# A change to a kernel

A Trainium2 kernel in raw Bass. Each change is traced through the code before it is run; then its result is given, and at the end why.

## The inputs

From the reference program:

~~~python
D_MODEL = 1024
BATCH = 1
SEQ = 512
DEPTH = 1
HEAD_DIM = 64
ATTN_GROUPS = ((128, 1), (512, 4), (2048, 16))
HEADS_PER_GROUP = 4
N_ATTN_HEADS = HEADS_PER_GROUP * len(ATTN_GROUPS)
ATTN_WIDTH = N_ATTN_HEADS * HEAD_DIM
ATTN_OUT_WIDTH = HEADS_PER_GROUP * HEAD_DIM
CONV_WIDTH = D_MODEL
CONV_K = 3
N_BUCKETS = 32
MAX_DISTANCE = 2048
N_EXPERTS = 32
TOP_K = 4
D_EXPERT = D_MODEL
SWIGLU_LIMIT = 7.0
SWIGLU_ALPHA = 1.702
MOE_BLOCK = 128
EPS = 1e-6
IN_SPLITS = (CONV_WIDTH, CONV_WIDTH, CONV_WIDTH, ATTN_WIDTH, ATTN_WIDTH, ATTN_WIDTH, D_MODEL, D_MODEL)
IN_WIDTH = sum(IN_SPLITS)
IN_CUTS = tuple(int(c) for c in np.cumsum(IN_SPLITS)[:-1])
kernel_name = "hybrid_gated_conv_dilated_attn_moe"
_drawn_inputs = setup_inputs
def setup_inputs(seed: int = 0) -> dict:
    key = jax.random.key(seed)
    ks = jax.random.split(key, 20)
    f32 = jnp.float32
    nrm = lambda k, shape, scale: jax.random.normal(k, shape, f32) * scale
    return {
        "x": nrm(ks[0], (BATCH, SEQ, D_MODEL), 1.0),
        "norm1_g": 1.0 + nrm(ks[1], (DEPTH, D_MODEL), 0.01),
        "w_in": nrm(ks[2], (DEPTH, D_MODEL, IN_WIDTH), D_MODEL ** -0.5),
        "q_norm_g": 1.0 + nrm(ks[3], (DEPTH, HEAD_DIM), 0.01),
        "k_norm_g": 1.0 + nrm(ks[4], (DEPTH, HEAD_DIM), 0.01),
        "rel_bias": nrm(ks[5], (N_BUCKETS, N_ATTN_HEADS), 0.1),
        "conv_w": nrm(ks[6], (DEPTH, CONV_K, CONV_WIDTH), CONV_K ** -0.5),
        "w_branch_conv": nrm(ks[7], (DEPTH, CONV_WIDTH, D_MODEL), CONV_WIDTH ** -0.5),
        "w_branch_attn": nrm(ks[8], (DEPTH, ATTN_OUT_WIDTH, D_MODEL), ATTN_OUT_WIDTH ** -0.5),
        "w_out": nrm(ks[9], (DEPTH, D_MODEL, D_MODEL), D_MODEL ** -0.5),
        "norm2_g": 1.0 + nrm(ks[10], (DEPTH, D_MODEL), 0.01),
        "w_router": nrm(ks[11], (DEPTH, D_MODEL, N_EXPERTS), D_MODEL ** -0.5),
        "b_router": nrm(ks[12], (DEPTH, N_EXPERTS), 0.01),
        "w_gate_up": nrm(ks[13], (DEPTH, N_EXPERTS, D_MODEL, 2 * D_EXPERT), D_MODEL ** -0.5),
        "b_gate_up": nrm(ks[14], (DEPTH, N_EXPERTS, 2 * D_EXPERT), 0.01),
        "w_down": nrm(ks[15], (DEPTH, N_EXPERTS, D_EXPERT, D_MODEL), D_EXPERT ** -0.5),
        "b_down": nrm(ks[16], (DEPTH, N_EXPERTS, D_MODEL), 0.01),
    }
def setup_inputs(seed=0):
    import zlib
    import numpy as np
    out = dict(_drawn_inputs(seed))
    spreads = {}
    factors = {'q_norm_g': 6.342, 'k_norm_g': 8.0, 'rel_bias': 2.986, 'b_gate_up': 8.0, 'b_down': 8.0}
    for name, (base, spread) in spreads.items():
        noise = np.random.default_rng([zlib.crc32(name.encode()), seed]).standard_normal(out[name].shape)
        drawn = base * np.exp(spread * noise) if base else spread * noise
        out[name] = __import__('jax').numpy.asarray(drawn.astype(out[name].dtype))
    for name, factor in factors.items():
        out[name] = (out[name] * factor).astype(out[name].dtype)
    return out
~~~

## The kernel

This version passes the check below. Parts that the changes do not touch are left out, as marked.

~~~python
import math
from contextlib import ExitStack
import numpy as np
import concourse.bass as bass
from concourse import mybir
F32 = mybir.dt.float32
F32R = mybir.dt.float32r
BF16 = mybir.dt.bfloat16
U32 = mybir.dt.uint32
ALU = mybir.AluOpType
ACT = mybir.ActivationFunctionType
AX = mybir.AxisListType
P = 128
D = 1024
S = 512
NB = S // P
KD = D // P
DH = 64
HPG = 4
NG = 3
NH = HPG * NG
QT = NH * DH // P
AW = NH * DH
# ... lines 24 to 32 left out
NSH = 2 * NB - 1
VEC = 2 * P
MAXOVER = S * TOPK // (P + 1)
# ... lines 36 to 38 left out
RAW = 3
# ... lines 40 to 44 left out
C_ID, C_TRI, C_BLK, C_ONE, C_IOTA = 0, 128, 256, 384, 512
# ... lines 46 to 49 left out
def constants():
# ... lines 51 to 54 left out
    c[:, C_BLK:C_BLK + P] = (p[:, None] // DH == p[None, :] // DH) / DH
# ... lines 56 to 62 left out
    c[:, C_SPARE] = S + p
# ... lines 64 to 86 left out
    for i in range(1, 4):
        order += [("gc", i), ("wbc", i)]
    order += [("ga", i) for i in range(4)]
    order += [("wo", i) for i in range(4)]
    return order
CHUNKS = weight_chunks()
NF = len(CHUNKS)
# ... lines 94 to 99 stand in the diff
    steps, unit = [], 0
    def units(n):
        nonlocal unit
        for _ in range(n):
            steps.append(("unit", unit))
            unit += 1
    for c in range(6):
        units(1)
        if c:
            steps.extend([("ss", 2 * c - 2), ("ss", 2 * c - 1)])
        units(1)
    units(1)
    steps.extend([("ss", 10), ("ss", 11)])
# ... lines 113 to 128 stand in the diff
def tile_events():
    ev = [("xT", k, k, "dve") for k in range(KD)]
    t = 0
    for kind, n in STEPS:
        if kind == "ss":
            ev.append(("ss", n, 4 + n % 4 if n < 10 else n % 2, "act"))
# ... lines 135 to 143 left out
        else:
            eng = {"cc": "act", "gc": "act", "ga": "act"}.get(name, "dve")
            ev += [(name, 2 * i + m, (t + m) % 4, eng) for m in range(2)]
            t += 2
    return ev
EVENTS = tile_events()
EV = {(kind, i): n for n, (kind, i, _, _) in enumerate(EVENTS)}
FREED = []
for _kind, _i, _bank, _eng in EVENTS:
    FREED.append((_eng, 1 + sum(e == _eng for e, _ in FREED)))
# ... lines 154 to 158 left out
for _n, _e in enumerate(EVENTS):
    BEFORE.append(max((m for m in range(_n) if EVENTS[m][2] == _e[2]), default=None))
def hybrid_block(nc, x, norm1_g, w_in, q_norm_g, k_norm_g, rel_bias, conv_w, w_branch_conv,
# ... lines 162 to 164 left out
    with ctx:
# ... lines 166 to 170 left out
        h2_dram = nc.dram_tensor("expert_inputs", (S, D), F32, kind="Internal").ap()
        slot_dram = nc.dram_tensor("slot_records", (P * NCOL, 2), U32, kind="Internal").ap()
        ps = ctx.enter_context(nc.psum_tensor("ps", [P, 8, 512], F32))
        cst = sb("cst", [P, C_END])
        small = sb("small", [P, 34 + KD])
        stat = sb("stat", [P, 32 + 4 * NB])
# ... lines 177 to 185 left out
        zT = sb("zT", [P, 2, KD, S], F32R)
        oT = sb("oT", [P, 2, 2, S], F32R)
        r1 = sb("r1", [P, 4 * D])
        r2 = sb("r2", [P, 6 * D])
        r3 = sb("r3", [P, 9 * 512])
        work = sb("work", [P, 4 * D])
        with nc.sbuf_tensor("hT", [P, 2, KD, S], F32R) as hT:
# ... lines 193 to 195 left out
        ident = cst[:, C_ID:C_ID + P]
        ones = cst[:, C_ONE:C_ONE + P]
        xin = r1[:, :].rearrange("p (b d) -> p b d", b=NB)
        v_sb = r1[:, 0:NB * AW].rearrange("p (b d) -> p b d", b=NB)
        t1 = r1[:, :].rearrange("p (k s) -> p k s", k=KD)
        h2 = xin
        xs = r1[:, 0:D]
        ysb = r1[:, D:2 * D]
        bdn = r1[:, 2 * D:3 * D]
        gT = r1[:, 3 * D:3 * D + P]
        qk = r2[:, :].rearrange("p (j s) -> p j s", j=2 * QT)
        ya = r2[:, 0:4 * D].rearrange("p (k s) -> p k s", k=KD)
        x2 = r2[:, 0:4 * D].rearrange("p (b d) -> p b d", b=NB)
        bk_sb = r2[0:BUCKETS + 1, 0:(NSH + 2) * VEC]
        vec_sb = r2[0:NH, (NSH + 2) * VEC:2 * (NSH + 2) * VEC]
        g2b = r2[:, 4 * D:5 * D]
        tail = r2[:, 4 * D:6 * D]
# ... lines 213 to 232 left out
        tb1 = r3[:, 0:HPG * NSH * P].rearrange("p (h n) -> p h n", h=HPG)
        tb23 = r3[:, HPG * NSH * P:].rearrange("p (h g n) -> p h g n", h=HPG, g=2)
        bpart = r3[0:3 * NE, 0:D].bitcast(BF16)
        braw = r3[0:3 * NE, D:3 * D]
        btmp = r3[0:3 * NE, 3 * D:4 * D].bitcast(BF16)
        lgT = r3[0:NE, D + MAXBLK * P // 2:D + MAXBLK * P // 2 + S]
# ... lines 239 to 246 stand in the diff
        act = work[:, 0:1024].rearrange("p (m n) -> p m n", m=2)
        g1b, u1b, sgb = work[:, 1024:1536], work[:, 1536:2048], work[:, 2048:2560]
        hot = work[:, 2560:3584].rearrange("p (e b n) -> p e b n", e=2, b=NB)
        byexp = work[:, 0:512].rearrange("p (b k e) -> p b k e", b=NB, k=TOPK)
        byoff = work[:, 512:1024].rearrange("p (b k e) -> p b k e", b=NB, k=TOPK)
        ov1 = work[:, 3072:3072 + MAXOVER * NE].rearrange("p (j e) -> p j e", e=NE)
        ov2 = work[:, 3584:3584 + MAXOVER * NE].rearrange("p (j e) -> p j e", e=NE)
        xTh, xTl = xT[:, 0:KD], xT[:, KD:2 * KD]
        aT = oT[:, :, :, :].rearrange("p a b (c n) -> p (a b c) n", n=P)
# ... lines 256 to 278 left out
        freed = {"act": sem("freed_act"), "dve": sem("freed_dve")}
        hi_ok = sem("hi_ok")
        squares_ok = sem("squares_ok")
        scores_pe, logits_ok, negmax_ok, exp_ok, recip_ok, probs_ok = [
            sem(n) for n in ("scores_pe", "logits_ok", "negmax_ok", "exp_ok", "recip_ok", "probs_ok")]
        probsT_pe, probsT_a, probsT_d = [sem(n) for n in ("probsT_pe", "probsT_a", "probsT_d")]
        values_pe, oT_hi, oT_lo = [sem(n) for n in ("values_pe", "oT_hi", "oT_lo")]
# ... lines 286 to 333 left out
        out_v = out[0:S].rearrange("(i b) d -> i b d", b=NB)
        h2_v = h2_dram.rearrange("(i b) d -> i b d", b=NB)
        def front_source(c):
            name, i = CHUNKS[c]
            cols = slice(256 * i, 256 * i + 256)
# ... lines 339 to 369 left out
        def toeplitz(head, g):
            v0 = 0 if g == 0 else NSH + g - 1
            nv = NSH if g == 0 else 1
            base = vec_dram[head:head + 1, VEC * v0:VEC * v0 + 1]
# ... lines 374 to 376 left out
        def _(sp):
# ... lines 378 to 387 left out
            for half in range(2):
                sp.dma_start(stage[32:33, DH * half:DH * half + DH], q_norm_g).then_inc(st_in, 16)
                sp.dma_start(stage[33:34, DH * half:DH * half + DH], k_norm_g).then_inc(st_in, 16)
            def load_front(c):
                if c >= RAW:
                    sp.wait_ge(split_lo, 2 * (c - RAW) + 2)
                dst = raw[:, c % RAW, :].rearrange("p (k n) -> p k n", k=2 if CHUNKS[c][0] == "wba" else KD)
                sp.dma_start(dst, front_source(c)).then_inc(rawin[c % RAW], 16)
# ... lines 396 to 398 left out
            sp.dma_start(vec_dram, vec_sb).then_inc(vec_out, 16)
            sp.wait_ge(vec_out, 16)
            for h in range(HPG):
                sp.dma_start(tb1[:, h, :].rearrange("p (v n) -> p v n", n=P), toeplitz(h, 0)).then_inc(tb_in, 16)
                for g in (1, 2):
                    sp.dma_start(tb23[:, h, g - 1:g, :], toeplitz(HPG * g + h, g)).then_inc(tb_in, 16)
# ... lines 405 to 411 stand in the diff
                    sp.wait_ge(merged_ok, KD)
                    for b in range(NB):
                        sp.dma_start(x2[:, b, :], x_v[:, b, :]).then_inc(x2_in, 16)
                    sp.dma_start(g2b, bass.AP(
                        norm2_g.tensor, norm2_g.offset, [[0, P], [1, D]])).then_inc(g2_in, 16)
                    sp.dma_start(wr_sb, w_router[0].rearrange("(k p) e -> p k e", p=P)).then_inc(wr_in, 16)
                    sp.dma_start(br_sb, bass.AP(b_router.tensor, b_router.offset, [[0, P], [1, NE]])).then_inc(wr_in, 16)
            def load_expert(g, c, e, first=False, what=None):
                dst, slot, _ = expert_raw(g, c)
# ... lines 421 to 423 left out
                if c < 8:
                    half, k0 = c // 4, 2 * (c % 4)
                    src = w_gate_up[0][bass.ds(e, 1)].rearrange("o (p k) (s n) -> p (o k s) n", p=P, s=2)[
                        :, 2 * k0:2 * k0 + 4, 512 * half:512 * half + 512]
                    dst = dst.rearrange("p (a n) -> p a n", a=4)
                else:
                    half, k0 = (c - 8) // 2, 2 * (c % 2)
                    src = w_down[0][bass.ds(e, 1)].rearrange("o (h p k) n -> p (o h) k n", h=2, p=P)[
                        :, half, k0:k0 + 2, :]
                    dst = dst.rearrange("p (k n) -> p k n", k=2)
                sp.dma_start(dst, src).then_inc(xraw_in[slot], 16)
# ... lines 435 to 465 left out
        def _(pe):
            def bank_free(ev):
                before = BEFORE[ev]
                if before is not None:
                    eng, n = FREED[before]
                    pe.wait_ge(freed[eng], n)
            def three(dst, a_hi, a_lo, b_hi, b_lo, start, stop):
                pe.matmul(dst, a_hi, b_hi, start=start, stop=False)
                pe.matmul(dst, a_hi, b_lo, start=False, stop=False)
                return pe.matmul(dst, a_lo, b_hi, start=False, stop=stop)
# ... lines 476 to 484 left out
            pe.transpose(ps[:, 7, 0:34 + KD], stage, ident[0:34 + KD, 0:34 + KD]).then_inc(pe_small, 1)
# ... lines 486 to 489 left out
            for k in range(KD):
                for b in range(NB):
                    last = pe.transpose(ps[:, k, P * b:P * b + P], xin[:, b, P * k:P * k + P], ident)
                last.then_inc(done, 1)
            def unit(n, tiles=(0, 1)):
                name, i = CHUNKS[n // 2]
                if 0 in tiles:
                    pe.wait_ge(split_lo, n + 1)
                wh, wl = w_hi[:, n % UN, :], w_lo[:, n % UN, :]
                h = n % 2
# ... lines 500 to 506 stand in the diff
                        c = slice(P * m, P * m + P)
                        for k in range(2):
                            last = three(ps[:, EVENTS[ev][2], :], wh[:, k, c], wl[:, k, c],
                                         oT[:, 0, k, :], oT[:, 1, k, :], k == 0, k == 1)
                    return last
                wh = wh.rearrange("p (k n) -> p k n", k=4)
                wl = wl.rearrange("p (k n) -> p k n", k=4)
                if name in ("v", "wo"):
                    src = hT if name == "v" else zT
                    for b in range(NB):
                        ev = EV[(name, 4 * i + b)]
                        if h == 0:
                            bank_free(ev)
                        for k in range(4):
# ... lines 521 to 523 left out
                            c = slice(P * b, P * b + P)
                            last = three(ps[:, EVENTS[ev][2], 0:256], src[:, 0, kk, c], src[:, 1, kk, c],
                                         wh[:, k, :], wl[:, k, :], kk == 0, kk == KD - 1)
                    return last
                src = zT if name == "wbc" else hT
                for m in tiles:
                    ev = EV[(name, 2 * i + m)]
                    if h == 0:
                        bank_free(ev)
                    for k in range(4):
                        kk = 4 * h + k
                        if m == 0:
                            pe.wait_ge(z_lo if name == "wbc" else freed["dve"], kk + 1)
                        c = slice(P * m, P * m + P)
                        last = three(ps[:, EVENTS[ev][2], :], wh[:, k, c], wl[:, k, c],
                                     src[:, 0, kk, :], src[:, 1, kk, :], kk == 0, kk == KD - 1)
                return last
            def square_sums(j):
                ev = EV[("ss", j)]
                bank_free(ev)
# ... lines 544 to 584 stand in the diff
                    unit(n, (1,) if ("half", n) in STEPS else (0, 1)).then_inc(used, 1)
                elif kind == "half":
                    unit(n, (0,))
                elif kind == "ss":
                    square_sums(n)
                elif kind == "S":
                    scores(n)
                elif kind == "T":
                    turn(n)
                elif kind == "PV":
                    values(n)
            pe.wait_ge(freed["dve"], FREED[EV[("wo", 4 * NB - 1)]][1])
            for k in range(KD):
                for b in range(NB):
                    last = pe.transpose(ps[:, k, P * b:P * b + P], x2[:, b, P * k:P * k + P], ident)
# ... lines 600 to 610 left out
            for b in range(NB):
                last = pe.transpose(ps[:, 1, NE * b:NE * b + NE], lgT[:, P * b:P * b + P], ident[0:NE, 0:NE])
# ... lines 613 to 634 left out
            pe.matmul(ps[:, 3, NE:2 * NE], nb_all, ident[0:NE, 0:NE], start=False, stop=True).then_inc(offsets_pe, 1)
            def turn_rows(half):
                for k in range(4):
                    last = pe.transpose(ps[:, bk_T + half, P * k:P * k + P],
                                        xs[:, 4 * half + k::KD], ident)
                last.then_inc(turned_pe, 1)
            def turn_act(half):
                for k in range(4):
                    last = pe.transpose(ps[:, bk_T + half, P * k:P * k + P], act[:, half, k::4], ident)
# ... lines 644 to 650 left out
            def gate_up(g, j):
                half, k = divmod(j, 8)
# ... lines 653 to 655 left out
                if k == 0:
                    for s in range(2):
                        pe.matmul(ps[:, base + s, :], sel[:, bass.ds(g, 1), :],
                                  bpart[:, D * s + 512 * half:D * s + 512 * half + 512],
# ... lines 660 to 684 left out
            for j in range(16):
                gate_up(0, j)
                if j == 3:
                    pe.wait_ge(gates_ok, 1)
                    pe.transpose(ps[:, bk_D, 0:P], gmat.rearrange("p b e -> p (b e)"), ident).then_inc(gT_pe, 1)
# ... lines 690 to 729 left out
        def _(sc):
            def split(n):
# ... lines 732 to 734 left out
                nc.scalar.activation(packed(w_hi, n), raw_unit(n, (n // 2) % RAW), ACT.Copy).then_inc(split_hi, 1)
            sc.wait_ge(eps_ok, 1)
            nc.scalar.activation(stat[:, 30:31], stat[:, 31:32], ACT.Sqrt)
            for b in range(NB):
# ... lines 739 to 741 left out
                nc.scalar.activation(work[:, 0:D] if b % 2 == 0 else work[:, D:2 * D], xin[:, b, :], ACT.Square,
                                     accum_out=stat[:, b:b + 1]).then_inc(ssq, 1)
            sc.wait_ge(ssq, NB)
            nc.scalar.activation(stat[:, 4:8], stat[:, 0:4], ACT.Sqrt, scale=1.0 / D,
                                 bias=stat[:, 31:32]).then_inc(rstd_s, 1)
            for j in range(5):
                w = min(512, (NSH + 2) * VEC - 512 * j)
                sc.wait_ge(pe_vec, j + 1)
                nc.scalar.activation(vec_sb[:, 512 * j:512 * j + w], ps[0:NH, j, 0:w], ACT.Copy).then_inc(vec_rd, 1)
# ... lines 751 to 753 left out
            for k in range(KD):
                sc.wait_ge(done, DONE[("xT", k)])
                nc.scalar.activation(hT[:, 0, k, :], ps[:, k, :], ACT.Copy, scale=small[:, k:k + 1]).then_inc(hi_ok, 1)
            for kind, n in STEPS:
                if kind == "unit":
                    if n + AHEAD < UF:
                        split(n + AHEAD)
                    name, i = CHUNKS[n // 2]
                    if name == "wba":
                        for m in range(4):
# ... lines 764 to 770 stand in the diff
                        continue
                    if name == "wo" and i == 3:
                        nc.scalar.activation(stat[:, 30:31], stat[:, 31:32], ACT.Sqrt)
                    if name == "wo":
                        for b in range(NB):
                            if i == 0 and b == 0:
                                sc.wait_ge(merged_lo, KD)
                            sc.wait_ge(freed["dve"], FREED[EV[("wo", NB * i + b)]][1])
                            if i or b:
                                sc.wait_ge(ssq, NB + NB * i + b)
                            nc.scalar.activation(work[:, 0:256], x2[:, b, 256 * i:256 * i + 256], ACT.Square,
                                                 accum_out=stat[:, 32 + NB * b + i:33 + NB * b + i]).then_inc(ssq, 1)
                        continue
                    for m in range(2):
                        t = 2 * i + m
                        if name in ("q", "k"):
                            j = t + (QT if name == "k" else 0)
                            ev = EV[(name, t)]
# ... lines 789 to 793 left out
                        if name == "cc":
                            ev = EV[(name, t)]
                            sc.wait_ge(used, n + 1)
                            if t == 0:
                                sc.wait_ge(freed["dve"], FREED[EV[("k", QT - 1)]][1])
                            if t >= 2:
                                sc.wait_ge(conv_ok, t - 1)
                            nc.scalar.activation(cu[:, m, :], ps[:, EVENTS[ev][2], :],
                                                 ACT.Copy).then_inc(freed["act"], 1)
                        if name == "cb":
                            sc.wait_ge(freed["dve"], FREED[EV[(name, t)]][1])
                            nc.scalar.activation(zT[:, 0, t, :], yv[:, m, :], ACT.Copy).then_inc(z_hi, 1)
                        if name in ("gc", "ga"):
                            ev = EV[(name, t)]
# ... lines 808 to 810 left out
                            elif name == "gc":
                                sc.wait_ge(freed["dve"], FREED[EV[("wbc", t - 2)]][1])
                            elif t < 2:
                                sc.wait_ge(freed["dve"], FREED[EV[("wbc", KD - 1)]][1])
                            else:
                                sc.wait_ge(merged_lo, t - 1)
                            nc.scalar.activation(cu[:, m, :], ps[:, EVENTS[ev][2], :],
                                                 ACT.Sigmoid).then_inc(freed["act"], 1)
                        if name == "ga":
                            sc.wait_ge(merged_ok, t + 1)
                            nc.scalar.activation(zT[:, 0, t, :], cu[:, m, :], ACT.Copy).then_inc(merged_hi, 1)
                elif kind == "ss":
                    ev = EV[("ss", n)]
                    sc.wait_ge(done, DONE[("ss", n)])
                    if n >= 2:
                        j = n - 2
                        sc.wait_ge(freed["dve"], FREED[EV[("q", j) if j < QT else ("k", j - QT)]][1])
                    nc.scalar.activation(cu[:, n % 2, :], ps[:, EVENTS[ev][2], :], ACT.Sqrt,
# ... lines 829 to 846 stand in the diff
                sc.wait_ge(xraw_in[slot], 16 * nth)
                sc.wait_ge(used, unit_base(g) + (2 * c - XUN + 2))
                nc.scalar.activation(expert_pair(0, c), chunk, ACT.Copy).then_inc(split_hi, 2)
            sc.wait_ge(sum_ok, 1)
            nc.scalar.activation(stat[:, 16:20], stat[:, 12:16], ACT.Sqrt, scale=1.0 / D,
                                 bias=stat[:, 31:32]).then_inc(rstd_s, 1)
            for k in range(0, KD, 2):
                sc.wait_ge(h2T_pe, k + 1)
                nc.scalar.activation(h2T[:, k, :], ps[:, k, :], ACT.Copy,
                                     scale=small[:, 34 + k:35 + k]).then_inc(h2T_a, 1)
# ... lines 857 to 860 left out
            nc.scalar.activation(lgT, ps[0:NE, 0, :], ACT.Copy).then_inc(logitsT_ok, 1)
            sc.wait_ge(top4_ok, 1)
            nc.scalar.activation(gate, gate, ACT.Exp).then_inc(gate_exp_ok, 1)
            for c in range(3, XUN // 2):
                split_expert(0, c)
            for half in range(2):
                sc.wait_ge(turned_pe, 2 + half)
                nc.scalar.activation(xTh[:, 4 * half:4 * half + 4, :],
                                     ps[:, bk_T + half, :].rearrange("p (k n) -> p k n", n=P),
                                     ACT.Copy).then_inc(turned_hi, 1)
            sc.wait_ge(blocks_ok, 2)
            nblk = sc.value_load(ublk[0:1, NCOL:NCOL + 1], min_val=NE, max_val=MAXBLK)
            def turned(g, which, dst, bank):
                sc.wait_ge(turned_pe, tile(g, which))
                nc.scalar.activation(dst, ps[:, bank, :].rearrange("p (k n) -> p k n", n=P),
                                     ACT.Copy).then_inc(turned_hi, 1)
            def sigmoid(g, half):
                sc.wait_ge(used, unit_base(g) + (8 * half + 8))
                nc.scalar.activation(g1b, ps[:, bk_A + 2 * half, :], ACT.Relu, scale=-1.0,
                                     bias=stat[:, 24:25]).then_inc(gate_clamped, 1)
                sc.wait_ge(gate_clamped, 2 * g + half + 1)
                sc.wait_ge(act_ok, 2 * g + half + 1)
                nc.scalar.activation(sgb, g1b, ACT.Sigmoid, scale=-ALPHA,
                                     bias=stat[:, 25:26]).then_inc(sigmoid_ok, 1)
            def store_y(g, units, stored):
# ... lines 886 to 888 left out
                for s in range(2):
                    nc.scalar.activation(ysb[:, 512 * s:512 * s + 512], ps[:, bk_D + s, :],
                                         ACT.Copy, scale=uix[:, 2:3].bitcast(F32)).then_inc(y_ok, 1)
# ... lines 892 to 923 left out
        def _(ve):
            links = [0]
            def link(ins):
                links[0] += 1
                ins.then_inc(chain, 1)
                ve.wait_ge(chain, links[0])
# ... lines 930 to 935 left out
            nc.vector.memset(stat[:, 31:32], EPS).then_inc(eps_ok, 1)
# ... lines 937 to 945 left out
            nc.vector.tensor_scalar(small[:, 32:33], small[:, 32:33], DH ** -0.5, None, ALU.mult).then_inc(small_rd, 1)
            ve.wait_ge(rstd_s, 1)
            link(nc.vector.reciprocal(stat[:, 4:8], stat[:, 4:8]))
            for b in range(NB):
                nc.vector.tensor_scalar(xin[:, b, :], xin[:, b, :], stat[:, 4 + b:5 + b], None,
                                        ALU.mult).then_inc(xn_ok, 1)
# ... lines 952 to 954 left out
            for k in range(KD):
                ve.wait_ge(hi_ok, k + 1)
                nc.vector.scalar_tensor_tensor(hT[:, 1, k, :], ps[:, k, :], small[:, k:k + 1],
                                               hT[:, 0, k, :].bitcast(F32), ALU.mult,
                                               ALU.subtract).then_inc(freed["dve"], 1)
            def convolve(m, t):
                u, y = cu[:, m, :], yv[:, m, :]
                tap = [small[:, 8 + KD * i + t:9 + KD * i + t] for i in range(3)]
                link(nc.vector.tensor_scalar(y, u, tap[2], None, ALU.mult))
                def add(dst, src, w):
                    link(nc.vector.scalar_tensor_tensor(dst, src, w, dst, ALU.mult, ALU.add))
                add(y[:, P:S], u[:, 0:S - P], tap[1])
                add(y[:, 1:P], u[:, S - P:S - 1], tap[1])
                add(y[:, 2 * P:S], u[:, 0:S - 2 * P], tap[0])
                y2, u2 = [a.rearrange("p (b n) -> p b n", b=NB) for a in (y, u)]
                nc.vector.scalar_tensor_tensor(y2[:, 0:2, 1:P], u2[:, 2:4, 0:P - 1], tap[0], y2[:, 0:2, 1:P],
                                               ALU.mult, ALU.add).then_inc(conv_ok, 1)
            for kind, n in STEPS:
                if kind == "unit":
# ... lines 974 to 980 left out
                    if name in ("v", "wo"):
                        for b in range(NB):
                            ev = EV[(name, NB * i + b)]
                            ve.wait_ge(used, n + 1)
                            src = ps[:, EVENTS[ev][2], 0:256]
                            if name == "v":
                                nc.vector.tensor_copy(v_sb[:, b, 256 * i:256 * i + 256], src).then_inc(freed["dve"], 1)
                            else:
                                dst = x2[:, b, 256 * i:256 * i + 256]
# ... lines 990 to 992 left out
                                nc.vector.tensor_tensor(dst, src, dst, ALU.add).then_inc(freed["dve"], 1)
                        continue
                    for m in range(2):
                        t = 2 * i + m
                        if name == "cx":
                            ev = EV[(name, t)]
                            ve.wait_ge(freed["act"], FREED[EV[("cc", t)]][1])
                            ve.wait_ge(used, n + 1)
                            nc.vector.tensor_tensor(cu[:, m, :], cu[:, m, :], ps[:, EVENTS[ev][2], :],
                                                    ALU.mult).then_inc(freed["dve"], 1)
                        if name == "cx" and m == 1:
                            ve.wait_ge(freed["dve"], FREED[ev][1])
# ... lines 1005 to 1007 left out
                        if name == "cb":
                            ev = EV[(name, t)]
                            ve.wait_ge(used, n + 1)
                            ve.wait_ge(conv_ok, t + 1)
                            nc.vector.tensor_tensor(yv[:, m, :], yv[:, m, :], ps[:, EVENTS[ev][2], :],
                                                    ALU.mult).then_inc(freed["dve"], 1)
                            ve.wait_ge(z_hi, t + 1)
                            nc.vector.tensor_tensor(zT[:, 1, t, :], yv[:, m, :], zT[:, 0, t, :].bitcast(F32),
                                                    ALU.subtract).then_inc(z_lo, 1)
                        if name == "wbc":
                            ev = EV[(name, t)]
# ... lines 1019 to 1025 stand in the diff
                            ve.wait_ge(freed["act"], FREED[EV[("ga", t)]][1])
                            link(nc.vector.tensor_tensor(cu[:, m, :], cu[:, m, :], ya[:, t, :], ALU.mult))
                            nc.vector.tensor_tensor(cu[:, m, :], cu[:, m, :], t1[:, t, :], ALU.add).then_inc(merged_ok, 1)
                            ve.wait_ge(merged_hi, t + 1)
                            nc.vector.tensor_tensor(zT[:, 1, t, :], cu[:, m, :], zT[:, 0, t, :].bitcast(F32),
                                                    ALU.subtract).then_inc(merged_lo, 1)
                elif kind == "ss":
                    j = n
                    proj = EV[("q", j) if j < QT else ("k", j - QT)]
                    ve.wait_ge(freed["act"], FREED[EV[("ss", j)]][1])
                    link(nc.vector.reciprocal(cu[:, j % 2, :], cu[:, j % 2, :]))
                    if j == 0:
                        ve.wait_ge(vec_out, 16)
                    g = small[:, 32:33] if j < QT else small[:, 33:34]
                    dst, a, b = [t.rearrange("p (b n) -> p b n", b=NB) for t in (
                        qk[:, j, :], ps[:, EVENTS[proj][2], :], cu[:, j % 2, :])]
                    if j < QT:
# ... lines 1043 to 1072 stand in the diff
                ve.wait_ge(split_hi, unit_base(g) + (2 * c + 2))
                nc.vector.tensor_tensor(expert_pair(1, c), chunk, expert_pair(0, c).bitcast(F32),
                                        ALU.subtract).then_inc(split_lo, 2)
            ve.wait_ge(ssq, NB + 4 * NB)
            nc.vector.tensor_reduce(stat[:, 12:16], stat[:, 32:32 + 4 * NB].rearrange("p (b i) -> p b i", b=NB),
                                    AX.X, ALU.add).then_inc(sum_ok, 1)
            def half_turned(k):
                ve.wait_ge(h2T_pe, k + 1)
                nc.vector.tensor_scalar(h2T[:, k, :], ps[:, k, :], small[:, 34 + k:35 + k], None,
                                        ALU.mult).then_inc(h2T_d, 1)
            half_turned(1)
            ve.wait_ge(rstd_s, 2)
            nc.vector.reciprocal(stat[:, 16:20], stat[:, 16:20]).then_inc(rstd2_ok, 1)
# ... lines 1086 to 1089 left out
            for b in range(NB):
                nc.vector.scalar_tensor_tensor(h2[:, b, :], x2[:, b, :], stat[:, 16 + b:17 + b], g2b,
                                               ALU.mult, ALU.mult).then_inc(h2_ok, 1)
            split_expert(0, 0)
            ve.wait_ge(logit_rows_pe, 1)
            for b in range(NB):
                last = nc.vector.scalar_tensor_tensor(lgt[:, b, :], ps[:, 1, NE * b:NE * b + NE],
                                                      stat[:, 16 + b:17 + b], br_sb, ALU.mult, ALU.add)
# ... lines 1098 to 1101 left out
            link(nc.vector.tensor_scalar(idxf[:, :, 0:TOPK], idx8[:, :, 0:TOPK], 1.0, None, ALU.add))
# ... lines 1103 to 1109 left out
            nc.vector.tensor_reduce(msk, ohk.rearrange("p b k e -> p b e k"), AX.X, ALU.add).then_inc(chosen_ok, 1)
            ve.wait_ge(ranks_pe, 1)
            ve.wait_ge(chosen_ok, 1)
            link(nc.vector.scalar_tensor_tensor(sg1, ps[:, 1, 0:P].rearrange("p (b e) -> p b e", b=NB), 1.0, msk,
                                                ALU.add, ALU.mult))
            def gates():
                ve.wait_ge(gate_exp_ok, 1)
                link(nc.vector.tensor_reduce(stat[:, 20:24], gate, AX.X, ALU.add))
                link(nc.vector.reciprocal(stat[:, 20:24], stat[:, 20:24]))
                link(nc.vector.tensor_tensor(gate, gate, stat[:, 20:24].unsqueeze(2).to_broadcast([P, NB, TOPK]),
                                             ALU.mult))
                nc.vector.tensor_copy(rec[:, :, 1].bitcast(F32).rearrange("p (b k) -> p b k", b=NB),
                                      gate).then_inc(records_ok, 1)
            def gates_by_expert():
                for b in range(NB):
                    last = nc.vector.tensor_tensor(ohk[:, b], ohk[:, b],
                                                   gate[:, b, :].unsqueeze(2).to_broadcast([P, TOPK, NE]), ALU.mult)
                link(last)
                nc.vector.tensor_reduce(gmat, ohk.rearrange("p b k e -> p b e k"), AX.X, ALU.add).then_inc(gates_ok, 1)
            def place_records():
                for b in range(NB):
                    last = nc.vector.tensor_tensor(byoff[:, b], ohk[:, b],
                                                   off32.unsqueeze(1).to_broadcast([P, TOPK, NE]), ALU.mult)
                link(last)
                link(nc.vector.tensor_reduce(o16, byoff.rearrange("p b k e -> p (b k) e"), AX.X, ALU.add))
# ... lines 1135 to 1140 left out
                link(nc.vector.scalar_tensor_tensor(o16, o16, float(NE + 1), q16[:, 0, :], ALU.add, ALU.mult))
                link(nc.vector.tensor_tensor(o16v, o16v, e16, ALU.add))
                link(nc.vector.tensor_tensor(q16[:, 1, :], q16[:, 1, :], q16[:, 2, :], ALU.add))
                link(nc.vector.tensor_tensor(o16, o16, q16[:, 1, :], ALU.add))
                link(nc.vector.tensor_tensor(q16[:, 1, :], q16[:, 1, :], q16[:, 0, :], ALU.add))
                link(nc.vector.scalar_tensor_tensor(r16, q16[:, 1, :], -float(P), r16, ALU.mult, ALU.add))
                link(nc.vector.scalar_tensor_tensor(o16, r16, float(NCOL), o16, ALU.mult, ALU.add))
                nc.vector.tensor_scalar(record_at[:, :], o16, -float(NCOL + 1), None, ALU.add).then_inc(places_ok, 1)
# ... lines 1149 to 1157 left out
            nc.vector.tensor_tensor(nbk[:, 3:4], nbk[:, 0:1], nbk[:, 2:3], ALU.add).then_inc(blocks_ok, 1)
            ve.wait_ge(turned_pe, 1)
            ve.wait_ge(ix_set, 1)
            nc.vector.tensor_scalar(uix[:, 0:4:3], ps[:, bk_T, 0:2], float(OUT_OF_RANGE), None,
                                    ALU.add).then_inc(turned_read, 1)
# ... lines 1163 to 1173 left out
            nc.vector.tensor_scalar(ublk[:, NCOL:NCOL + 1], ps[:, 3, 2 * NE - 1:2 * NE], float(NE), None,
                                    ALU.add).then_inc(blocks_ok, 1)
            for half in range(2):
                ve.wait_ge(turned_hi, half + 1)
                dst = xTl[:, 4 * half:4 * half + 4, :]
# ... lines 1179 to 1191 left out
            def activate(g, half):
                ve.wait_ge(sigmoid_ok, 2 * g + (half + 1))
                nc.vector.scalar_tensor_tensor(sgb, ps[:, bk_A + 2 * half, :], LIMIT, sgb, ALU.min,
                                               ALU.mult).then_inc(gate_up_ok, 1)
# ... lines 1196 to 1198 left out
                nc.vector.scalar_tensor_tensor(act[:, half, :], u1b, 1.0, sgb, ALU.add,
                                               ALU.mult).then_inc(act_ok, 1)
# ... lines 1201 to 1205 left out
            def add_down_bias(n):
                ve.wait_ge(down_bias_pe, n + 1)
                cols = slice(512 * n, 512 * n + 512)
                nc.vector.tensor_tensor(x2[:, :, cols], x2[:, :, cols], ps[:, bk_D:bk_D + NB, :],
                                        ALU.add).then_inc(x2_biased, 1)
# ... lines 1211 to 1252 left out
        def _(gp):
            links = [0]
            def link(ins):
                links[0] += 1
                ins.then_inc(pchain, 1)
                gp.wait_ge(pchain, links[0])
# ... lines 1259 to 1275 left out
            last_token = gp.to_reg(S - 1)
# ... lines 1277 to 1299 left out
            over = slice(NE, MAXBLK)
            def total(dst, src):
                w = NE
                while w > 2:
                    w //= 2
                    link(nc.gpsimd.tensor_tensor(src[:, :, 0:w], src[:, :, 0:w], src[:, :, w:2 * w], ALU.add))
                link(nc.gpsimd.tensor_tensor(dst, src[:, :, 0], src[:, :, 1], ALU.add))
            def over_experts():
# ... lines 1308 to 1311 left out
                link(nc.gpsimd.tensor_tensor(ov1, ov1, ov2, ALU.mult))
                link(nc.gpsimd.tensor_tensor(ov2, ov1, erow, ALU.mult))
# ... lines 1314 to 1316 left out
            def over_selectors():
                link(nc.gpsimd.tensor_scalar(sel[:, over, :], eb[0:3 * NE, over].unsqueeze(2).to_broadcast(
                    [3 * NE, MAXOVER, P]), cst[0:3 * NE, C_RMOD:C_RMOD + 1], None, ALU.is_equal))
                link(nc.gpsimd.tensor_scalar(eb, eb, 1.0, -1.0, ALU.max, ALU.add))
# ... lines 1321 to 1325 left out
            def gather_next(g):
                gp.wait_ge(turned_pe, tile(g, BEGIN))
                nc.gpsimd.tensor_copy(uix[:, 0:1], slots[:, bass.ds(g + 3, 1), 0]).then_inc(column_ok, 1)
                gp.wait_ge(column_ok, g)
                gp.sem_inc(gp_step, 1)
                gather()
            def scatter(g, earlier, outputs):
# ... lines 1333 to 1335 left out
                gp.wait_ge(y_ok, outputs)
                gp.wait_ge(row_column_ok, g)
                gp.sem_inc(gp_step, 1)
                nc.gpsimd.indirect_dma_start(
                    out=out, out_offset=bass.IndirectOffsetOnAxis(ap=uix[:, 1:2], axis=0),
                    in_=ysb, in_offset=None, compute_op=ALU.add).then_inc(y_out, 16)
            def stored(blocks):
# ... lines 1343 to 1354 stand in the diff
                g = before + 1
                scatter(g, 2 * before, 2 * before + 2)
                gather_next(g)
                stored(before)
            scatter(nblk, 2 * but_one, 2 * nblk)
            stored(but_one)
# ... lines 1361 to 1364 left out
def kernel(**inputs):
# ... lines 1366 to 1372 left out
    for name, a in given.items():
        arrays[f"in_{name}"] = a
        args.append(nc.dram_tensor(f"in_{name}", a.shape, mybir.dt.from_np(a.dtype), kind="ExternalInput").ap())
    args.append(nc.dram_tensor("out", (S + P, D), F32, kind="ExternalOutput").ap())
    hybrid_block(nc, *args)
    r = run_bass_kernel_spmd(nc, [arrays], core_ids=[0])
    return r.results[0]["out"][0:S].reshape(1, S, D)
~~~

## The check

Each version is built for the chip and then run in the instruction-level simulator with its race detector on. The run must end, and the outputs must be finite and agree with the reference within bounds. A version can fail by a data race, a semaphore race, a deadlock, NaN or inf, wrong values, a read of memory that it has not written, or a refusal by the build. The simulator fills memory that was never written with NaN and refuses most reads of bytes that still belong to an earlier tile. The race detector takes semaphore waits and drains, with what follows from them, as order. Queue order serves between TensorE's matmuls and transposes, except in the row-tile case below; on another engine it does not order a compute instruction's write after an earlier compute instruction's read, whatever the distance. It also counts as data races, when nothing orders them, two engines on one PSUM bank and 32-partition quadrant, reads included; two matmuls from different row tiles of one tiling mode into one bank and quadrant; and two Pool instructions in which different Q7 cores both read or both write the same 16 partitions, the cores being counted from each operand's start partition. A wait on an engine's compute instruction covers its earlier compute instructions. Most reads of SBUF or PSUM bytes last written under another tensor's name are refused, padding included.

## Change 1, to the kernel above

~~~diff
--- before.py
+++ after.py
@@ -94,6 +94,7 @@
 UF = 2 * NF
 CPE = 12
 UPE = 2 * CPE
+PAIRS = HPG // 2 * NB
 IN_COL = {"cb": 0, "cc": D, "cx": 2 * D, "q": 3 * D, "k": 3 * D + AW, "v": 3 * D + 2 * AW,
           "gc": 3 * D + 3 * AW, "ga": 4 * D + 3 * AW}
 def front_steps():
@@ -113,16 +114,9 @@
     units(5)
     halves = [(kind, n) for n in range(unit, unit + 24) for kind in ("half", "unit")]
     unit += 24
-    steps.extend([halves[0], ("S", 0), ("M", 0)])
-    for u in range(HPG * NB):
-        steps.extend(halves[3 * u + (u == 0):3 * u + 2])
-        if u + 1 < HPG * NB:
-            steps.append(("S", u + 1))
-        steps.append(("T", u))
-        if u + 1 < HPG * NB:
-            steps.append(("M", u + 1))
-        steps.append(halves[3 * u + 2])
-        steps.append(("PV", u))
+    for n in range(PAIRS):
+        steps.extend([("S", n), ("M", n)] + halves[6 * n:6 * n + 3] + [("T", n)])
+        steps.extend(halves[6 * n + 3:6 * n + 5] + [("PV", n), halves[6 * n + 5]])
     units(UF - unit)
     return steps
 STEPS = front_steps()
@@ -239,8 +233,9 @@
         sel = r3[0:3 * NE, D:D + MAXBLK * P // 2].bitcast(BF16).rearrange("p (g n) -> p g n", n=P)
         cu = work[:, 0:1024].rearrange("p (m s) -> p m s", m=2)
         yv = work[:, 1024:2048].rearrange("p (m s) -> p m s", m=2)
-        prob = work[:, 2048:2816]
-        pT = work[:, 2816:3584]
+        prob = work[:, 2048:3584].rearrange("p (e n) -> p e n", e=2)
+        pT = r1[:, 3 * D:4 * D].rearrange("p (e n) -> p e n", e=2)
+        pT23 = work[:, 3584:4096].rearrange("p (e n) -> p e n", e=2)
         relm = work[0:BUCKETS + 1, 3584:3584 + NH]
         stage = work[0:34 + KD, 3600:3728]
         h2T = work[:, :].rearrange("p (k s) -> p k s", k=KD)
@@ -405,7 +400,7 @@
             for c in range(RAW, NF):
                 load_front(c)
                 if CHUNKS[c] == ("gc", 1):
-                    sp.wait_ge(logits_ok, HPG * NB)
+                    sp.wait_ge(logits_ok, PAIRS)
                     for part in range(3):
                         sp.dma_start(braw[NE * part:NE * part + NE, :], b_gate_up[0]).then_inc(bias_in, 16)
                 if CHUNKS[c] == ("wo", 3):
@@ -500,7 +495,7 @@
                 if name == "wba":
                     wh = wh.rearrange("p (k n) -> p k n", k=2)
                     wl = wl.rearrange("p (k n) -> p k n", k=2)
-                    pe.wait_ge(oT_lo, HPG * NB)
+                    pe.wait_ge(oT_lo, PAIRS)
                     for m in range(4):
                         ev = EV[("wba", 4 * h + m)]
                         bank_free(ev)
@@ -544,41 +539,43 @@
                 pe.wait_ge(squares_ok, j + 1)
                 pe.matmul(ps[:, EVENTS[ev][2], :], cst[:, C_BLK:C_BLK + P], yv[:, j % 2, :],
                           start=True, stop=True).then_inc(done, 1)
-            def scores(u):
-                hh, b = divmod(u, NB)
-                half = slice(DH * (hh % 2), DH * (hh % 2) + DH)
-                if u == 0:
+            def scores(n):
+                pair, b = divmod(n, NB)
+                if n == 0:
                     pe.wait_ge(freed["dve"], FREED[EV[("k", QT - 1)]][1])
                     for bb in range(NB):
-                        eng, n = FREED[EV[("v", 2 * NB + bb)]]
-                        pe.wait_ge(freed[eng], n)
+                        eng, m = FREED[EV[("v", 2 * NB + bb)]]
+                        pe.wait_ge(freed[eng], m)
                 else:
-                    pe.wait_ge(logits_ok, u)
+                    pe.wait_ge(logits_ok, n)
+                    pe.wait_ge(oT_lo, n)
                 for g in range(NG):
-                    j = 2 * g + hh // 2
+                    j = 2 * g + pair
                     keys = slice(0, S) if g == 0 else slice(P * b, P * b + P)
-                    dst = ps[:, 4, :] if g == 0 else ps[:, 5, P * (g - 1):P * g]
-                    last = pe.matmul(dst, qk[half, j, P * b:P * b + P], qk[half, QT + j, keys],
-                                     start=True, stop=True)
+                    for e in range(2):
+                        half = slice(DH * e, DH * e + DH)
+                        dst = ps[:, 4 + e, :] if g == 0 else ps[:, 6 + e, P * (g - 1):P * g]
+                        last = pe.matmul(dst, qk[half, j, P * b:P * b + P], qk[half, QT + j, keys],
+                                         start=True, stop=True)
                 last.then_inc(scores_pe, 1)
-            def turn(u):
-                pe.wait_ge(probs_ok, u + 1)
-                if u:
-                    pe.wait_ge(oT_lo, u)
+            def turn(n):
+                pe.wait_ge(probs_ok, 2 * n + 2)
                 for c in range(6):
-                    last = pe.transpose(ps[:, 6 + c // 4, P * (c % 4):P * (c % 4) + P],
-                                        prob[:, P * c:P * c + P], ident)
+                    for e in range(2):
+                        dst = ps[:, 4 + e, P * c:P * c + P] if c < 4 else ps[:, 6 + e, P * (c - 4):P * (c - 3)]
+                        last = pe.transpose(dst, prob[:, e, P * c:P * c + P], ident)
                 last.then_inc(probsT_pe, 1)
-            def values(u):
-                hh, b = divmod(u, NB)
-                pe.wait_ge(probsT_a, u + 1)
-                pe.wait_ge(probsT_d, u + 1)
-                dst = ps[DH * (hh % 2):DH * (hh % 2) + DH, 7, 256:256 + P]
+            def values(n):
+                pair, b = divmod(n, NB)
+                pe.wait_ge(probsT_a, n + 1)
+                pe.wait_ge(probsT_d, n + 1)
                 for c in range(6):
-                    g = 0 if c < 4 else c - 3
-                    head = HPG * g + hh
-                    last = pe.matmul(dst, v_sb[:, c if c < 4 else b, DH * head:DH * head + DH],
-                                     pT[:, P * c:P * c + P], start=(c == 0), stop=(c == 5))
+                    for e in range(2):
+                        head = HPG * (0 if c < 4 else c - 3) + 2 * pair + e
+                        src = pT[:, e, P * c:P * c + P] if c < 4 else pT23[:, e, P * (c - 4):P * (c - 3)]
+                        last = pe.matmul(ps[DH * e:DH * e + DH, 7, 256:256 + P],
+                                         v_sb[:, c if c < 4 else b, DH * head:DH * head + DH], src,
+                                         start=(c == 0), stop=(c == 5))
                 last.then_inc(values_pe, 1)
             for kind, n in STEPS:
                 if kind == "unit":
@@ -764,7 +761,7 @@
                             ev = EV[("wba", 4 * (n % 2) + m)]
                             sc.wait_ge(used, n + 1)
                             if n % 2 == 0 and m == 0:
-                                sc.wait_ge(scores_pe, HPG * NB)
+                                sc.wait_ge(scores_pe, PAIRS)
                             nc.scalar.activation(ya[:, 4 * (n % 2) + m, :], ps[:, EVENTS[ev][2], :],
                                                  ACT.Copy).then_inc(freed["act"], 1)
                     if n % 2 == 0:
@@ -829,18 +826,20 @@
                                          bias=stat[:, 31:32]).then_inc(freed["act"], 1)
                 elif kind == "M":
                     sc.wait_ge(negmax_ok, n + 1)
-                    nc.scalar.activation(prob, prob, ACT.Exp, bias=stat[:, 8:9],
-                                         accum_out=stat[:, 9:10]).then_inc(exp_ok, 1)
+                    for e in range(2):
+                        nc.scalar.activation(prob[:, e, :], prob[:, e, :], ACT.Exp, bias=stat[:, 8 + e:9 + e],
+                                             accum_out=stat[:, 12 + e:13 + e]).then_inc(exp_ok, 1)
                     sc.wait_ge(recip_ok, n + 1)
-                    nc.scalar.activation(prob, prob, ACT.Copy, scale=stat[:, 11:12]).then_inc(probs_ok, 1)
+                    for e in range(2):
+                        nc.scalar.activation(prob[:, e, :], prob[:, e, :], ACT.Copy,
+                                             scale=stat[:, 14 + e:15 + e]).then_inc(probs_ok, 1)
                 elif kind == "T":
                     sc.wait_ge(probsT_pe, n + 1)
-                    nc.scalar.activation(pT[:, 0:512], ps[:, 6, :], ACT.Copy).then_inc(probsT_a, 1)
+                    nc.scalar.activation(pT, ps[:, 4:6, :], ACT.Copy).then_inc(probsT_a, 1)
                 elif kind == "PV":
-                    hh, b = divmod(n, NB)
-                    half = slice(DH * (hh % 2), DH * (hh % 2) + DH)
+                    pair, b = divmod(n, NB)
                     sc.wait_ge(values_pe, n + 1)
-                    nc.scalar.activation(oT[half, 0, hh // 2, P * b:P * b + P][:, ::-1], ps[half, 7, 256:256 + P],
+                    nc.scalar.activation(oT[:, 0, pair, P * b:P * b + P][:, ::-1], ps[:, 7, 256:256 + P],
                                          ACT.Copy).then_inc(oT_hi, 1)
             def split_expert(g, c):
                 chunk, slot, nth = expert_raw(g, c)
@@ -1019,7 +1018,7 @@
                             ve.wait_ge(used, n + 1)
                             ve.wait_ge(freed["act"], FREED[EV[("gc", t)]][1])
                             if t == 0:
-                                ve.wait_ge(values_pe, HPG * NB)
+                                ve.wait_ge(values_pe, PAIRS)
                             nc.vector.tensor_tensor(t1[:, t, :], cu[:, m, :], ps[:, EVENTS[ev][2], :],
                                                     ALU.mult).then_inc(freed["dve"], 1)
                         if name == "ga":
@@ -1043,30 +1042,30 @@
                         dst = dst[:, :, ::-1]
                     nc.vector.scalar_tensor_tensor(dst, a, g, b, ALU.mult, ALU.mult).then_inc(freed["dve"], 1)
                 elif kind == "M":
-                    hh, b = divmod(n, NB)
+                    pair, b = divmod(n, NB)
+                    heads = slice(2 * pair, 2 * pair + 2)
                     if n == 0:
                         ve.wait_ge(tb_in, 16 * NH)
                     else:
                         ve.wait_ge(probsT_pe, n)
                     ve.wait_ge(scores_pe, n + 1)
                     lo = P * (NB - 1 - b)
-                    nc.vector.tensor_tensor(prob[:, 0:512], ps[:, 4, :], tb1[:, hh, lo:lo + 512], ALU.add)
-                    link(nc.vector.tensor_tensor(prob[:, 512:768], ps[:, 5, 0:256],
-                                                 tb23[:, hh].rearrange("p g n -> p (g n)"), ALU.add))
-                    nc.vector.tensor_reduce(stat[:, 10:11], prob, AX.X, ALU.max).then_inc(logits_ok, 1)
+                    nc.vector.tensor_tensor(prob[:, :, 0:512], ps[:, 4:6, :], tb1[:, heads, lo:lo + 512], ALU.add)
+                    link(nc.vector.tensor_tensor(prob[:, :, 512:768], ps[:, 6:8, 0:256],
+                                                 tb23[:, heads].rearrange("p h g n -> p h (g n)"), ALU.add))
+                    nc.vector.tensor_reduce(stat[:, 10:12], prob, AX.X, ALU.max).then_inc(logits_ok, 1)
                     ve.wait_ge(logits_ok, n + 1)
-                    nc.vector.tensor_scalar(stat[:, 8:9], stat[:, 10:11], -1.0, None, ALU.mult).then_inc(negmax_ok, 1)
-                    ve.wait_ge(exp_ok, n + 1)
-                    nc.vector.reciprocal(stat[:, 11:12], stat[:, 9:10]).then_inc(recip_ok, 1)
+                    nc.vector.tensor_scalar(stat[:, 8:10], stat[:, 10:12], -1.0, None, ALU.mult).then_inc(negmax_ok, 1)
+                    ve.wait_ge(exp_ok, 2 * n + 2)
+                    nc.vector.reciprocal(stat[:, 14:16], stat[:, 12:14]).then_inc(recip_ok, 1)
                 elif kind == "T":
                     ve.wait_ge(probsT_pe, n + 1)
-                    nc.vector.tensor_copy(pT[:, 512:768], ps[:, 7, 0:256]).then_inc(probsT_d, 1)
+                    nc.vector.tensor_copy(pT23, ps[:, 6:8, 0:256]).then_inc(probsT_d, 1)
                 elif kind == "PV":
-                    hh, b = divmod(n, NB)
-                    half = slice(DH * (hh % 2), DH * (hh % 2) + DH)
+                    pair, b = divmod(n, NB)
                     ve.wait_ge(oT_hi, n + 1)
-                    hi, lo = [oT[half, i, hh // 2, P * b:P * b + P][:, ::-1] for i in range(2)]
-                    nc.vector.tensor_tensor(lo, ps[half, 7, 256:256 + P], hi.bitcast(F32),
+                    hi, lo = [oT[:, i, pair, P * b:P * b + P][:, ::-1] for i in range(2)]
+                    nc.vector.tensor_tensor(lo, ps[:, 7, 256:256 + P], hi.bitcast(F32),
                                             ALU.subtract).then_inc(oT_lo, 1)
             def split_expert(g, c):
                 chunk, _, _ = expert_raw(g, c)
@@ -1343,12 +1342,12 @@
                 gp.wait_ge(y_out, 16 * blocks)
                 gp.sem_inc(rows_free, 1)
             gp.wait_ge(slots_in, 16)
+            gather_next(1)
             over_experts()
             gp.wait_ge(x2_biased, 2)
             for b in range(NB):
                 gp.dma_start(out_v[:, b, :], x2[:, b, :]).then_inc(out_set, 16)
             gp.dma_start(out[S:S + P, :], x2[:, 0, :]).then_inc(out_set, 16)
-            gather_next(1)
             over_selectors()
             gp.wait_ge(out_set, 16 * (NB + 1))
             with gp.Fori(1, but_one) as before:
~~~

### Trace

1. Hunks in order.
 - `PAIRS = HPG // 2 * NB` = 8.
 - `front_steps`: the 16-unit schedule becomes 8 pairs over the same 48-entry `halves`.
 - Buffers: `prob` is work 2048:3584, `pT` is r1 3072:4096, `pT23` is work 3584:4096.
 - SP: the `braw` load waits `logits_ok` for 8. PE: `wba` waits `oT_lo` for 8.
 - PE `scores`, `turn`, `values`: banks 4 to 7, two heads per step, `probs_ok` 2n+2.
 - ACT: `wba` waits `scores_pe` for 8; M has two Exp and two Copy; T copies banks 4:6; PV covers all partitions.
 - DVE: `wbc` waits `values_pe` for 8; M, T, PV work on pairs; stat columns 8 to 15.
 - Pool: `gather_next(1)` moves ahead of `over_experts()`.

2. Schedule. Pair n takes halves 6n to 6n+5: n=0 gives 0..5, n=4 gives 24..29, n=7 gives 42..47. Every half and unit appears once and in the old order. The printed tile events of the projections name banks by `(t + m) % 4`, so their order and `FREED` counts do not move with S, T or PV as far as the printed lines show; lines 135 to 143 are left out. `scores(0)` now precedes the first half. It waits for the last `k` and the third `v` chunk, both freed by steps already passed.

3. Can the engines block each other? At S(n) PE waits `logits_ok` n and `oT_lo` n, from M(n-1) and PV(n-1). DVE and ACT reach those before the unit that follows them, and need only `values_pe` n, which PE issued earlier. At T(n) PE waits `probs_ok` 2n+2, from ACT's M(n), which needs `scores_pe` n+1 through DVE. PE, ACT and DVE walk one list, and each wait between them names the same or an earlier step. SP stops after chunk ("gc", 1) until `logits_ok` is 8. M(7) now stands before halves[42]; formerly the last M stood before halves[44]. Fewer splits are thus demanded ahead of it, and that stall is no closer to a cycle.

4. PSUM in `scores`: e=0 reads partitions 0:64 and writes banks 4 and 6; e=1 reads 64:128 and writes banks 5 and 7. Do two row tiles share a bank? `ps[:, 4 + e, :]` and `ps[:, 6 + e, ...]` keep each row tile in its own banks, as the Trainium skill's PSUM page demands of row tiles. Before n=0, banks 4 to 7 held the square sums and, last, the third `v` chunk; for the square sums, the wait on the last `k` follows DVE's use of all of them, and the wait on the third `v` chunk follows DVE's copies of it. Before n=1, ACT's read of banks 4:6 is covered by `probsT_a` in `values(0)`, DVE's of 6:8 by `probsT_d`, and both reads of bank 7 columns 256:384 by `oT_lo` 1, since DVE waited `oT_hi` 1.

5. `turn(n)` overwrites the scores. DVE's adds out of banks 4:8 are over, because `logits_ok` precedes `negmax_ok`, `exp_ok`, `recip_ok` and `probs_ok`. ACT then reads banks 4 and 5 while DVE reads 6 and 7: disjoint. PE touches bank 7 again only after both. ACT reads bank 7 in PV, DVE after `oT_hi` n+1. No pair of engines meets in one bank.

6. Accumulation in `values`: the chains for e=0 and e=1 interleave in bank 7, each with `start=(c == 0)`. Does e=1's start clear e=0's bits? Outputs lie on partitions 0:64 and 64:128, that is quadrants 0,1 and 2,3. The Trainium skill's PSUM page makes the zero region bank × quadrants written, so groups in different quadrants are independent. Only bits are cleared, and columns 0:256 have already been copied out. The column tiles may share a bank.

7. Indices. Pair 1, e=1, g=2: head 8+2+1=11; tile j=5 upper half holds head 11. In `values`, c=5 gives 4*2+2+1=11; c=3 gives head 3 and key block 3. `tb1[:, heads, lo:lo + 512]` has heads 2:4, with lo=384 at b=0, end 896 = 7*128. `tb23[:, heads]` flattens to 256 per head. `tensor_reduce` gives [P, 2] from [P, 2, 768]. `oT[:, 0, pair, ...]` puts head 2*pair+e on partitions 64e, as before. Each DVE add takes one PSUM input.

8. `prob` and stat reuse. M(1) on DVE writes `prob` after `probsT_pe` 1. Column 8:10 is rewritten after `exp_ok` 2 via `probs_ok`. ACT's accumulators 12:14 at n=1 follow `recip_ok` 1. DVE's 14:16 follow `probsT_pe` 1, hence ACT's Copies. DVE's rewrite of 10:12 follows its own read through `negmax_ok`, ACT, PE. ACT's in-place Copy follows both Exps, since `recip_ok` n+1 came after `exp_ok` 2n+2. At n=7 the wait is 16, the total. Later `sum_ok` writes stat 12:16 after `ssq` 20, well behind ACT's last M.

9. `pT` in r1. `v_sb` ends at 4*768 = 3072, where `pT` starts; 2*512 reaches 4096 exactly. Older bytes there are `xin` block 3: ACT's Square is behind `ssq`, DVE's scaling and PE's transposes are behind PE's `probsT_pe` 1. Later bytes are `t1[:, 6:8]`, and DVE waits `values_pe` 8 at t=0. ACT rewrites `pT` at T(n) after `values_pe` n. Nothing open there.

10. `pT23` covers `relm` and `stage`. Their PE reads precede PE's `probsT_pe` 1, which DVE waits for. DVE rewrites at T(n) after `oT_hi` n, hence after `values(n-1)`. `h2T[:, 7, :]` comes much later, behind `h2T_pe`. `cu` and `yv` end at 2048, below `prob`. One name, `work`, throughout.

11. Handover. `braw` overwrites the bias tables after `logits_ok` 8, whose reduce follows the linked adds. `ya` overwrites `qk` after `scores_pe` 8. The `wba` products wait `oT_lo` 8. Any use of a 16 count in left-out lines cannot be judged.

12. Pool move. `gather_next(1)` waits `turned_pe` for `tile(1, BEGIN)`, whose value is left out. Could PE's first block need `over_experts` or the output copies first? The first turned rows use the first gather, and `sel` for block 0 lies outside `over`. `x2_biased` comes from DVE and needs no Pool result printed here. `slots_in` still precedes the read of `slots`. The rewritten `xs` and `uix[:, 0:1]` are free once block 1's rows are turned; `bdn` and `gT` lie elsewhere in r1. `over_experts` uses work 3072:3552 and 3584:4064, above the `act` to `sgb` range ending at 2560, so running later meets no printed writer. Its body is partly unseen.

13. Weighing. No fault was found. The riskiest new access is the interleaved pair of accumulations in bank 7 beside DVE's reads, closed by `pe.wait_ge(probsT_d, n + 1)`, the quadrant split, and `pe.wait_ge(oT_lo, n)`. The residue is the Pool reordering against unseen lines. The forecast is a pass.

Verdict before the run: it passes the check (chance of passing: 83 in 100).

### Result

The version passed the check. It also gave the right result on a Trainium2 chip.

## Why change 1 passed

A near version failed with a data race:

~~~text
PsumBankConflict: PSUM bank conflict (core 0): PE WRITE(ps) and the earlier Activation READ(ps) both use PSUM bank 7, partitions 0-31, and nothing orders them: the earlier instruction is Activation instruction #74 and engine PE is only synchronized with Activation instructions through #70.
Prior Instruction I-4272 : ACT Activation wait:S[values_pe]>=1 out=[dt.float32r@oT_set+127:[[2048, 128], [-1, 128]]] in=[dt.float32@ps_set+3840:[[4096, 128], [1, 128]], 0, 1, 0] func=ActivationFunctionType.Copy  update:S[oT_hi]++1
[cut]
~~~

From that version to this one:

~~~diff
--- before.py
+++ after.py
@@ -549,4 +549,5 @@
                 else:
                     pe.wait_ge(logits_ok, n)
+                    pe.wait_ge(oT_lo, n)
                 for g in range(NG):
                     j = 2 * g + pair
@@ -560,6 +561,4 @@
             def turn(n):
                 pe.wait_ge(probs_ok, 2 * n + 2)
-                if n:
-                    pe.wait_ge(oT_lo, n)
                 for c in range(6):
                     for e in range(2):
~~~

The weakest place is bank 7. `values(n)` leaves its sums in `ps[:, 7, 256:256 + P]`, ACT reads them into `oT_hi`, DVE reads them again into `oT_lo`, and the next `scores` writes `ps[:, 6 + e, P * (g - 1):P * g]`, which for e=1 is bank 7 on all partitions. The columns differ, but the check's rule and the PSUM page count bank and quadrant, not columns.

`pe.wait_ge(oT_lo, n)` in `scores` keeps this right. DVE raises `oT_lo` only after waiting for `oT_hi`, so this one wait covers both reads.

The near version had that wait in `turn`, after `scores` had already written. `logits_ok` 1 dates from `M` of pair 0, and `probsT_a` 1 covers ACT only as far as its copy of banks 4 and 5. Neither covers the later `PV` read. The message names that read: I-4272, waiting `values_pe` >= 1, reading bank 7 from column 256 and raising `oT_hi`. It does not identify the PE write; it is likely the first e=1 product with g=1 of `scores(1)`. The two differing hunks move exactly this wait, and the message's "nothing orders them" then no longer applies.

The trace in hindsight. The forecast was right. Step 4 decided it: it puts both reads of bank 7 columns 256:384 behind `oT_lo` 1 before `scores(1)`. Step 13 names the same wait, though it stresses the accumulation in `values` and DVE's reads, while the near message names ACT's read. Step 4 has a false phrase: "DVE's use of all of them" for the square sums. ACT reads those banks with Sqrt; DVE reads `cu` and the projection bank. The order still holds, since DVE waits `freed["act"]` before raising the `k` count. Steps 2, 11 and 12 rested partly on left-out lines; the pass settles their doubts for the simulator, and the chip run gave the right result.

To carry over. When a change moves a matmul output into a PSUM bank whose other columns another engine still reads, check that the wait for the last reader stands before the first write to that bank, not before a later step.
